# A change to a kernel

A Trainium2 kernel in Tile. Each change is traced through the code before it is run; then its result is given, and at the end why.

## The inputs

From the reference program:

~~~python
D_MODEL = 1024
BATCH = 1
SEQ = 256
DEPTH = 1
D_MIX = D_MODEL
D_A = D_MIX // 2
D_B = D_MIX - D_A
HEAD_CH = 64
N_HEADS_A = D_A // HEAD_CH
N_HEADS_B = D_B // HEAD_CH
CONV_A_WIDTH = 3
CONV_B_WIDTH = 31
D_IN = 3 * D_A + 2 * D_B
N_GROUPS = 4
EXPERTS_PER_GROUP = 8
N_EXPERTS = N_GROUPS * EXPERTS_PER_GROUP
TOP_K_IN_GROUP = 2
D_EXPERT = D_MODEL // 2
EPS = 1e-6
kernel_name = "hybrid_shortconv_conformer_hmoe_encoder"
_drawn_inputs = setup_inputs
def setup_inputs(seed: int = 0) -> dict:
    key = jax.random.key(seed)
    ks = jax.random.split(key, 20)
    f32 = jnp.float32
    nrm = lambda k, shape, scale: jax.random.normal(k, shape, f32) * scale
    L = DEPTH
    return {
        "x": jax.random.normal(ks[0], (BATCH, SEQ, D_MODEL), f32),
        "norm_mix_g": 1.0 + nrm(ks[1], (L, D_MODEL), 0.02),
        "w_in": nrm(ks[2], (L, D_MODEL, D_IN), D_MODEL ** -0.5),
        "conv_a_w": nrm(ks[3], (L, CONV_A_WIDTH, D_A), CONV_A_WIDTH ** -0.5),
        "conv_b_w": nrm(ks[4], (L, CONV_B_WIDTH, D_B), CONV_B_WIDTH ** -0.5),
        "conv_b_bias": nrm(ks[5], (L, D_B), 0.02),
        "ln_b_g": 1.0 + nrm(ks[6], (L, D_B), 0.02),
        "ln_b_b": nrm(ks[7], (L, D_B), 0.02),
        "beta_a": 1.0 + nrm(ks[8], (L, D_A), 0.02),
        "beta_b": 1.0 + nrm(ks[9], (L, D_B), 0.02),
        "w_out": nrm(ks[10], (L, D_MIX, D_MODEL), D_MIX ** -0.5),
        "norm_ffn_g": 1.0 + nrm(ks[11], (L, D_MODEL), 0.02),
        "w_route_group": nrm(ks[12], (L, D_MODEL, N_GROUPS), D_MODEL ** -0.5),
        "b_route_group": nrm(ks[13], (L, N_GROUPS), 0.01),
        "w_route_expert": nrm(ks[14], (L, D_MODEL, N_EXPERTS), D_MODEL ** -0.5),
        "b_route_expert": nrm(ks[15], (L, N_EXPERTS), 0.01),
        "w1": nrm(ks[16], (L, N_EXPERTS, D_MODEL, D_EXPERT), D_MODEL ** -0.5),
        "w3": nrm(ks[17], (L, N_EXPERTS, D_MODEL, D_EXPERT), D_MODEL ** -0.5),
        "w2": nrm(ks[18], (L, N_EXPERTS, D_EXPERT, D_MODEL), D_EXPERT ** -0.5),
        "norm_final_g": 1.0 + nrm(ks[19], (D_MODEL,), 0.02),
    }
def setup_inputs(seed=0):
    import zlib
    import numpy as np
    out = dict(_drawn_inputs(seed))
    spreads = {}
    factors = {'ln_b_g': 3.265,
     'ln_b_b': 3.61,
     'beta_a': 3.465,
     'beta_b': 3.23,
     'norm_ffn_g': 2.863,
     'b_route_group': 8.0,
     'b_route_expert': 4.232,
     'norm_final_g': 2.838}
    for name, (base, spread) in spreads.items():
        noise = np.random.default_rng([zlib.crc32(name.encode()), seed]).standard_normal(out[name].shape)
        drawn = base * np.exp(spread * noise) if base else spread * noise
        out[name] = __import__('jax').numpy.asarray(drawn.astype(out[name].dtype))
    for name, factor in factors.items():
        out[name] = (out[name] * factor).astype(out[name].dtype)
    return out
~~~

## The kernel

This version passes the check below. Lines that stand in the diff are not repeated here, as marked.

~~~python
from contextlib import ExitStack
import concourse.bass as bass
import concourse.tile as tile
from concourse import mybir
from concourse.bass import ds
# ... lines 6 to 11 stand in the diff
AF = mybir.ActivationFunctionType
OP = mybir.AluOpType
AX = mybir.AxisListType
PSUM = bass.MemoryType.PSUM
P = 128
T = 256
D = 1024
KD = D // P
CM = 512
NB = CM // P
E_ALL = 32
GRP = 4
EPG = E_ALL // GRP
F = 512
KF = F // P
CAP = 64
EPS = 1e-6
NEG = -1e30
BIG = 1024.0
RING = 20
WA, WB = 3, 31
HALO = (WB - 1) // 2
@with_exitstack
def encoder_kernel(ctx, tc, x, norm_mix_g, w_in, conv_a_w, conv_b_w, conv_b_bias, ln_b_g, ln_b_b,
                   beta_a, beta_b, w_out, norm_ffn_g, w_route_group, b_route_group,
                   w_route_expert, b_route_expert, w1, w3, w2, norm_final_g, out):
    nc = tc.nc
    PE, V, S, G = nc.tensor, nc.vector, nc.scalar, nc.gpsimd
    ring = ctx.enter_context(tc.tile_pool(name="ring", bufs=RING))
# ... lines 41 to 46 stand in the diff
    COL = {"i": 0, "b": 1, "c": 2, "v": 3, "g": 4}
    for name in "gvcib":
        c0 = COL[name] * CM
# ... lines 50 to 56 stand in the diff
    w2_v = w2[0].rearrange("e (p k) d -> e p k d", k=KF)
    for pr in range(E_ALL // 2):
        for nm, wv, hk in (("w1", w1_v, 4), ("w3", w3_v, 4), ("w2", w2_v, 2)):
            for h in range(2):
# ... lines 61 to 123 stand in the diff
    G.iota(ioe, pattern=[[1, E_ALL]], base=0, channel_multiplier=0, allow_small_or_imprecise_dtypes=True)
    gid = cst.tile([P, GRP, EPG], FT, name="gid")
    G.iota(gid, pattern=[[1, GRP], [0, EPG]], base=0, channel_multiplier=0,
           allow_small_or_imprecise_dtypes=True)
# ... lines 128 to 148 stand in the diff
        for k in range(KD):
            o = pt[k // 2][:, (k % 2) * T + h * P:(k % 2) * T + h * P + P]
            PE.matmul(o, xk[:, k], dg[:, h], start=True, stop=True)
    for k in range(KD):
        o = pt[k // 2][:, (k % 2) * T:(k % 2) * T + T]
        if k % 2:
# ... lines 155 to 357 stand in the diff
    iotab = iota
    def onehot(pr, sc):
        g = wk.tile([P, 2, 2 * CAP], FT, name="gt", bufs=3)
        for h in range(2):
            for e in range(2):
                n = 2 * pr + e
                V.tensor_scalar(g[:, h, e * CAP:(e + 1) * CAP], iotab, pm[:, h, n:n + 1], sc(h, n),
                                op0=OP.is_equal, op1=OP.mult)
        return g
    def gather(pr):
        g = onehot(pr, lambda h, n: r2[:, h:h + 1])
        xg = wk.tile([P, KD, 2 * CAP], FT, name="xg")
        for q in range(2):
            p = ps.tile([P, 4, P], FT, name="gp", tag="mm")
            for k in range(4):
                for h in range(2):
                    xk = x1[:, h].rearrange("p (d k) -> p k d", k=KD)
                    PE.matmul(p[:, k], xk[:, 4 * q + k], g[:, h], start=(h == 0), stop=(h == 1))
            V.tensor_tensor(xg[:, 4 * q:4 * q + 4], p,
                            g2[:, 4 * q:4 * q + 4, None].to_broadcast([P, 4, P]), op=OP.mult)
        return xg
    xgs = {0: gather(0)}
    w12 = cst.tile([P, 2, 2], FT, name="w12")
    pe_ = cst.tile([P, 2, GRP], FT, name="pe_")
    psel = cst.tile([P, 2], FT, name="psel")
    ngm = cst.tile([P, 2], FT, name="ngm")
    nem = cst.tile([P, 2], FT, name="nem")
    V.tensor_scalar(ngm, gm[:, :, 0], -1.0, None, op0=OP.mult)
    V.tensor_scalar(nem, em[:, :, 0], -1.0, None, op0=OP.mult)
    for h in range(2):
        S.activation(pe_[:, h], lg[:, h, 0:GRP], AF.Exp, bias=ngm[:, h:h + 1], accum_out=psel[:, h:h + 1])
        S.activation(w12[:, h], em[:, h, 0:2], AF.Exp, bias=nem[:, h:h + 1])
    wsum = cst.tile([P, 2], FT, name="wsum")
    V.tensor_tensor(wsum, w12[:, :, 0], w12[:, :, 1], op=OP.add)
    V.tensor_tensor(wsum, wsum, psel, op=OP.mult)
# ... lines 393 to 400 stand in the diff
    PE.matmul(cnt, ones_bf, mb[:, 1], start=False, stop=True)
    cmax = cst.tile([P, 1], FT, name="cmax")
    V.tensor_reduce(out=cmax, in_=cnt, axis=AX.X, op=OP.max)
    cint = cst.tile([P, 1], I32, name="cint")
    V.tensor_copy(cint, cmax)
    accm = acc_tiles()
    NP = E_ALL // 2
    def spread(pr):
        g = onehot(pr, lambda h, n: cw[:, h, n:n + 1])
        p = ps.tile([P, 2, P], FT, name="gwp", tag="mm")
        for h in range(2):
            PE.transpose(p[:, h], g[:, h], ident)
        gw = wk.tile([P, 2, P], FT, name="gw")
        S.copy(gw, p)
        return gw
    def hidden(pr):
        xg = xgs.pop(pr)
        hs = []
        for nm in ("w1", "w3"):
            p = ps.tile([P, F], FT, name="ph", tag="h")
            for k in range(KD):
                for e in range(2):
                    w = tiles[nm, 2 * pr + e, k // 4]
                    PE.matmul(p[e * CAP:(e + 1) * CAP], xg[:, k, e * CAP:(e + 1) * CAP], w[:, k % 4],
                              start=(k == 0), stop=(k == KD - 1))
            hs.append(p)
            if nm == "w1":
                sl = wk.tile([P, F], FT, name="sl", bufs=1)
                S.activation(sl, p, AF.Silu)
        a = wk.tile([P, F], FT, name="a")
        V.tensor_tensor(a, hs[1], sl, op=OP.mult)
        return a
    def turn(a):
        p = ps.tile([P, KF, P], FT, name="tp", tag="mm")
        ak = a.rearrange("p (f k) -> p k f", k=KF)
        for k in range(KF):
            PE.transpose(p[:, k], ak[:, k], ident)
        at = wk.tile([P, KF, P], FT, name="at")
        V.tensor_copy(at, p)
        return at
    def down(pr, at):
        ys = []
        for nh in range(2):
            p = ps.tile([P, 512], FT, name="yp", tag="mm")
            for k in range(KF):
                for e in range(2):
                    w = tiles["w2", 2 * pr + e, k // 2]
                    PE.matmul(p[e * CAP:(e + 1) * CAP], at[:, k, e * CAP:(e + 1) * CAP],
                              w[:, k % 2, nh * 512:(nh + 1) * 512], start=(k == 0), stop=(k == KF - 1))
            ysb = wk.tile([P, 512], FT, name="ysb", bufs=3)
            S.copy(ysb, p)
            ys.append(ysb)
        return ys
    def combine(pr, gw, ys):
        for h in range(2):
            for nh in range(2):
                PE.matmul(accm[h][nh], gw[:, h], ys[nh], start=(pr == 0), stop=(pr == NP - 1))
    def general():
        top = nc.values_load(cint[0:1, 0:1], min_val=0, max_val=T)
        with tc.If(top > CAP):
            cr = wk.tile([P, 2, E_ALL], FT, name="cr", bufs=1)
            V.tensor_scalar(cr, pm, float(CAP), None, op0=OP.is_ge)
            V.tensor_tensor(cr, cr, cw, op=OP.mult)
            cr2 = wk.tile([P, 2, E_ALL], FT, name="cr2", bufs=1)
            tT = ring.tile([P, KD, T], FT, name="tT", tag="wt")
            dg2 = wk.tile([P, 2, P], FT, name="dg2", bufs=1)
            for h in range(2):
                V.tensor_scalar(dg2[:, h], ident, r2[:, h:h + 1], None, op0=OP.mult)
                xk = x1[:, h].rearrange("p (d k) -> p k d", k=KD)
                for k in range(KD):
                    p = ps.tile([P, P], FT, name="ftp", tag="mm")
                    PE.matmul(p, xk[:, k], dg2[:, h], start=True, stop=True)
                    V.tensor_scalar(tT[:, k, h * P:(h + 1) * P], p, g2[:, k:k + 1], None, op0=OP.mult)
            with tc.For_i(0, E_ALL) as e:
                def fetch(wv, k, n):
                    ts = []
                    for h in range(2):
                        t = ring.tile([P, 2048], FT, name="ft", tag="wt")
                        tv = t.rearrange("p (a b) -> p a b", b=n)
                        nc.sync.dma_start(out=tv, in_=wv[ds(e, 1)][0][:, h * (k // 2):(h + 1) * (k // 2), :])
                        ts.append(tv)
                    return ts
                f1 = fetch(w1_v, KD, F)
                f3 = fetch(w3_v, KD, F)
                f2 = fetch(w2_v, KF, D)
                for h in range(2):
                    hs = []
                    for f in (f1, f3):
                        p = ps.tile([P, F], FT, name="fh", tag="h")
                        for k in range(KD):
                            PE.matmul(p, tT[:, k, h * P:(h + 1) * P], f[k // 4][:, k % 4],
                                      start=(k == 0), stop=(k == KD - 1))
                        hs.append(p)
                    sl = wk.tile([P, F], FT, name="sl", bufs=1)
                    S.activation(sl, hs[0], AF.Silu)
                    a = wk.tile([P, F], FT, name="a")
                    V.scalar_tensor_tensor(a, hs[1], cr[:, h, 0:1], sl, op0=OP.mult, op1=OP.mult)
                    at = turn(a)
                    for nh in range(2):
                        p = ps.tile([P, 512], FT, name="fy", tag="mm")
                        for k in range(KF):
                            PE.matmul(p, at[:, k], f2[k // 2][:, k % 2, nh * 512:(nh + 1) * 512],
                                      start=(k == 0), stop=(k == KF - 1))
                        sl_ = slice(nh * 512, (nh + 1) * 512)
                        V.tensor_tensor(x1[:, h, sl_], p, x1[:, h, sl_], op=OP.add)
                V.tensor_copy(cr2[:, :, 0:E_ALL - 1], cr[:, :, 1:E_ALL])
                V.tensor_copy(cr[:, :, 0:E_ALL - 1], cr2[:, :, 0:E_ALL - 1])
# ... lines 508 to 514 stand in the diff
            gfrow = ring.tile([P, 2048], FT, name="gfrow", tag="wt")[0:1, 0:D]
            S.dma_start(out=gfrow, in_=norm_final_g.rearrange("(o d) -> o d", o=1))
            gfb = ring.tile([P, 2048], FT, name="gfb", tag="wt")[:, 0:D]
            for nh in range(2):
# ... lines 519 to 530 stand in the diff
    combine(*prev)
    ov = out[0].rearrange("(h p) d -> p h d", p=P)
    for h in range(2):
        for nh in range(2):
            sl = slice(nh * 512, (nh + 1) * 512)
            V.tensor_tensor(x1[:, h, sl], accm[h][nh], x1[:, h, sl], op=OP.add)
        jk = wk.tile([P, KD, 2 * CAP], FT, name="xg")
        S.activation(jk.rearrange("p a b -> p (a b)"), x1[:, h], AF.Square, accum_out=ss[:, h:h + 1])
        S.activation(r2[:, h:h + 1], ss[:, h:h + 1], AF.Sqrt, bias=epst, scale=1.0 / D)
        V.reciprocal(r2[:, h:h + 1], r2[:, h:h + 1])
        V.scalar_tensor_tensor(x1[:, h], x1[:, h], r2[:, h:h + 1], gfb, op0=OP.mult, op1=OP.mult)
        nc.sync.dma_start(out=ov[:, h], in_=x1[:, h])
_INS = ["x", "norm_mix_g", "w_in", "conv_a_w", "conv_b_w", "conv_b_bias", "ln_b_g", "ln_b_b",
        "beta_a", "beta_b", "w_out", "norm_ffn_g", "w_route_group", "b_route_group",
        "w_route_expert", "b_route_expert", "w1", "w3", "w2", "norm_final_g"]
_OUTS = [((1, 256, 1024), "float32")]
def kernel(**inputs):
    import numpy as _np
    import concourse.bacc as _bacc
    import concourse.tile as _tile
    from concourse.bass_utils import run_bass_kernel_spmd as _run
    nc = _bacc.Bacc("TRN2", target_bir_lowering=False, num_devices=1)
    arrays, args = {}, []
    for name in _INS:
        a = _np.ascontiguousarray(inputs[name])
        arrays[f"in_{name}_dram"] = a
        args.append(nc.dram_tensor(f"in_{name}_dram", a.shape, mybir.dt.from_np(a.dtype), kind="ExternalInput").ap())
    for i, (shape, dtype) in enumerate(_OUTS):
        dt = mybir.dt.from_np(_np.dtype(dtype))
        args.append(nc.dram_tensor(f"out_{i}_dram", shape, dt, kind="ExternalOutput").ap())
    with _tile.TileContext(nc) as tc:
        encoder_kernel(tc, *args)
    r = _run(nc, [arrays], core_ids=[0])
    got = tuple(r.results[0][f"out_{i}_dram"] for i in range(len(_OUTS)))
    return got[0]
~~~

## The check

Each version is built for the chip and then run in the instruction-level simulator with its race detector on. The run must end, and the outputs must be finite and agree with the reference within bounds. A version can fail by a data race, a semaphore race, a deadlock, NaN or inf, wrong values, a read of memory that it has not written, or a refusal by the build. The simulator fills memory that was never written with NaN and refuses most reads of bytes that still belong to an earlier tile. Tile gives a tile its slot at its first write; tiles of one tag take their slots in the order in which the code first writes them, while other ready work may be reordered; a deadlock over slots is found when the kernel is built. The race detector takes semaphore waits and drains, with what follows from them, as order. Queue order serves between TensorE's matmuls and transposes, except in the row-tile case below; on another engine it does not order a compute instruction's write after an earlier compute instruction's read, whatever the distance. It also counts as data races, when nothing orders them, two engines on one PSUM bank and 32-partition quadrant, reads included; two matmuls from different row tiles of one tiling mode into one bank and quadrant; and two Pool instructions in which different Q7 cores both read or both write the same 16 partitions, the cores being counted from each operand's start partition. A wait on an engine's compute instruction covers its earlier compute instructions. Most reads of SBUF or PSUM bytes last written under another tensor's name are refused, padding included.

## Change 1, to the kernel above

~~~diff
--- before.py
+++ after.py
@@ -6,6 +6,7 @@
 from concourse.masks import make_identity
 from concourse._compat import with_exitstack
 FT = mybir.dt.float32
+FR = mybir.dt.float32r
 BF = mybir.dt.bfloat16
 I32 = mybir.dt.int32
 U32 = mybir.dt.uint32
@@ -41,6 +42,9 @@
     cst = ctx.enter_context(tc.tile_pool(name="cst", bufs=1))
     pacc = ctx.enter_context(tc.tile_pool(name="pacc", bufs=1, space=PSUM))
     ps = ctx.enter_context(tc.tile_pool(name="ps", bufs=2, space=PSUM))
+    mixctx = ExitStack()
+    mx = mixctx.enter_context(tc.tile_pool(name="mx", bufs=1))
+    mx2 = mixctx.enter_context(tc.tile_pool(name="mx2", bufs=2))
     ctx.enter_context(tc.manual_schedule())
     stream = []
     w_in_v = w_in[0].rearrange("(p k) c -> p k c", k=KD)
@@ -50,7 +54,7 @@
         for h in range(2):
             stream.append((("in", name, h), w_in_v[:, 4 * h:4 * h + 4, c0:c0 + CM]))
     w_out_v = w_out[0].rearrange("(b p) d -> p b d", p=P)
-    for j in (2, 3, 0, 1):
+    for j in range(4):
         stream.append((("out", j), w_out_v[:, 2 * j:2 * j + 2, :]))
     w1_v = w1[0].rearrange("e (p k) f -> e p k f", k=KD)
     w3_v = w3[0].rearrange("e (p k) f -> e p k f", k=KD)
@@ -61,63 +65,68 @@
                 for e in (2 * pr, 2 * pr + 1):
                     stream.append(((nm, e, h), wv[e][:, hk * h:hk * (h + 1), :]))
     tiles = {}
-    state = {"next": 0}
-    def load(n=1):
-        for _ in range(n):
-            i = state["next"]
-            if i >= len(stream):
-                return
-            key, src = stream[i]
-            t = ring.tile([P, 2048], FT, name="wt", tag="wt")
-            a = src.shape[1]
-            tv = t.rearrange("p (a b) -> p a b", a=a)
+    live = {"n": 0, "next": 0}
+    def slot(dt=FT, name="wt"):
+        live["n"] += 1
+        assert live["n"] <= RING
+        return ring.tile([P, 2048], dt, name=name, tag="wt")
+    def done(n):
+        live["n"] -= n
+    def fill(upto=None):
+        while live["n"] < RING and live["next"] < (len(stream) if upto is None else upto):
+            key, src = stream[live["next"]]
+            tv = slot().rearrange("p (a b) -> p a b", a=src.shape[1])
             nc.sync.dma_start(out=tv, in_=src)
             tiles[key] = tv
-            state["next"] += 1
+            live["next"] += 1
     x1 = cst.tile([P, 2, D], FT, name="x1")
     xv = x[0].rearrange("(h p) d -> p h d", p=P)
     nc.sync.dma_start(out=x1[:, 0], in_=xv[:, 0])
     nc.sync.dma_start(out=x1[:, 1], in_=xv[:, 1])
-    load(RING)
-    mixctx = ExitStack()
-    mx = mixctx.enter_context(tc.tile_pool(name="mx", bufs=1))
-    mx2 = mixctx.enter_context(tc.tile_pool(name="mx2", bufs=2))
+    fill(14)
     NPR = WB + WA + 5
     R_B, R_A, R_BIAS, R_LG, R_LB, R_BA, R_BB = 0, WB, WB + WA, WB + WA + 1, WB + WA + 2, WB + WA + 3, WB + WA + 4
-    prow = mx.tile([NPR, CM], FT, name="prow")
-    S.dma_start(out=prow[0:WB], in_=conv_b_w[0])
-    S.dma_start(out=prow[R_A:R_A + WA], in_=conv_a_w[0])
-    for r, a in ((R_BIAS, conv_b_bias), (R_LG, ln_b_g), (R_LB, ln_b_b), (R_BA, beta_a), (R_BB, beta_b)):
-        S.dma_start(out=prow[r:r + 1], in_=a)
-    g1 = cst.tile([P, KD], FT, name="g1")
-    S.dma_start(out=g1, in_=norm_mix_g.rearrange("o (p k) -> (o p) k", k=KD))
-    g2 = cst.tile([P, KD], FT, name="g2")
-    S.dma_start(out=g2, in_=norm_ffn_g.rearrange("o (p k) -> (o p) k", k=KD))
-    NR = GRP + E_ALL
-    wr = cst.tile([P, KD, NR], FT, name="wr")
-    S.dma_start(out=wr[:, :, 0:GRP], in_=w_route_group[0].rearrange("(p k) r -> p k r", k=KD))
-    S.dma_start(out=wr[:, :, GRP:NR], in_=w_route_expert[0].rearrange("(p k) r -> p k r", k=KD))
-    brow = cst.tile([1, NR], FT, name="brow")
-    S.dma_start(out=brow[:, 0:GRP], in_=b_route_group)
-    S.dma_start(out=brow[:, GRP:NR], in_=b_route_expert)
     ident = cst.tile([P, P], FT, name="ident")
     make_identity(nc, ident)
+    g1 = cst.tile([P, KD], FT, name="g1")
+    G.dma_start(out=g1, in_=norm_mix_g.rearrange("o (p k) -> (o p) k", k=KD))
+    prow = mx.tile([NPR, CM], FT, name="prow", tag="prow")
+    G.dma_start(out=prow[0:WB], in_=conv_b_w[0])
+    for r, a in ((R_BIAS, conv_b_bias), (R_LG, ln_b_g), (R_LB, ln_b_b), (R_BA, beta_a), (R_BB, beta_b)):
+        G.dma_start(out=prow[r:r + 1], in_=a)
+    G.dma_start(out=prow[R_A:R_A + WA], in_=conv_a_w[0])
+    g2 = cst.tile([P, KD], FT, name="g2")
+    G.dma_start(out=g2, in_=norm_ffn_g.rearrange("o (p k) -> (o p) k", k=KD))
+    g2r = mx.tile([KD, P], FT, name="g2r")
+    G.dma_start(out=g2r, in_=norm_ffn_g.rearrange("o (k p) -> (o k) p", k=KD))
+    NR = 8 + E_ALL
+    wr = cst.tile([P, KD, NR], FT, name="wr")
+    V.memset(wr[:, :, GRP:8], 0.0)
+    G.dma_start(out=wr[:, :, 0:GRP], in_=w_route_group[0].rearrange("(k p) r -> p k r", k=KD))
+    G.dma_start(out=wr[:, :, 8:NR], in_=w_route_expert[0].rearrange("(k p) r -> p k r", k=KD))
+    brow = cst.tile([1, NR], FT, name="brow")
+    V.memset(brow[:, GRP:8], NEG)
+    G.dma_start(out=brow[:, 0:GRP], in_=b_route_group)
+    G.dma_start(out=brow[:, 8:NR], in_=b_route_expert)
     epst = cst.tile([P, 1], FT, name="epst")
     V.memset(epst, EPS)
     onesd = cst.tile([P, P], FT, name="onesd")
     V.memset(onesd, 1.0 / CM)
-    headm = cst.tile([P, P], FT, name="headm")
-    V.memset(headm, 0.0)
+    hsel = cst.tile([P, 2], FT, name="hsel")
+    V.memset(hsel, 0.0)
     for a in range(2):
-        V.memset(headm[64 * a:64 * a + 64, 64 * a:64 * a + 64], 1.0 / 64.0)
+        V.memset(hsel[64 * a:64 * a + 64, a:a + 1], 1.0 / 64.0)
     onerow = cst.tile([1, P], FT, name="onerow")
     V.memset(onerow, 1.0)
+    ones_bf = cst.tile([P, P], BF, name="ones_bf")
+    V.memset(ones_bf, 1.0)
+    ub = mx.tile([P, NB, T + 2 * HALO], FT, name="ub", tag="ub")
+    V.memset(ub[:, :, 0:HALO], 0.0)
+    V.memset(ub[:, :, T + HALO:], 0.0)
     tri = cst.tile([P, P], BF, name="tri")
     G.memset(tri, 1.0)
     G.affine_select(out=tri, in_=tri, compare_op=OP.is_gt, fill=0.0, base=0,
                     pattern=[[1, P]], channel_multiplier=-1)
-    ones_bf = cst.tile([P, P], BF, name="ones_bf")
-    V.memset(ones_bf, 1.0)
     iota = cst.tile([P, CAP], FT, name="iota")
     G.iota(iota, pattern=[[1, CAP]], base=0, channel_multiplier=0, allow_small_or_imprecise_dtypes=True)
     ioe = cst.tile([P, E_ALL], FT, name="ioe")
@@ -128,21 +137,18 @@
     def acc_tiles():
         return [[pacc.tile([P, 512], FT, name=f"acc{a}{b}", tag=f"acc{a}{b}") for b in range(2)]
                 for a in range(2)]
+    hT = mx.tile([P, KD, T], FT, name="hT", tag="hT")
+    junk = hT.rearrange("p k t -> p (k t)")
     ss = cst.tile([P, 2], FT, name="ss")
     r1 = cst.tile([P, 2], FT, name="r1")
-    dg = mx.tile([P, 2, P], FT, name="dg")
-    hT = mx.tile([P, KD, T], FT, name="hT", tag="hT")
+    dg = mx2.tile([P, 2, P], FT, name="dg", tag="sg")
+    S.activation(junk[:, 0:D], x1[:, 0], AF.Square, accum_out=ss[:, 0:1])
+    V.scalar_tensor_tensor(junk[:, D:], x1[:, 1], 1.0, x1[:, 1], op0=OP.mult, op1=OP.mult,
+                           accum_out=ss[:, 1:2])
     for h in range(2):
-        S.activation(hT.rearrange("p k t -> p (k t)")[:, h * D:(h + 1) * D], x1[:, h], AF.Square,
-                     accum_out=ss[:, h:h + 1])
         S.activation(r1[:, h:h + 1], ss[:, h:h + 1], AF.Sqrt, bias=epst, scale=1.0 / D)
         V.reciprocal(r1[:, h:h + 1], r1[:, h:h + 1])
         V.tensor_scalar(dg[:, h], ident, r1[:, h:h + 1], None, op0=OP.mult)
-    prm = cst.tile([P, NB, NPR], FT, name="prm")
-    pp = ps.tile([P, NB, NPR], FT, name="pp", tag="mm")
-    for b in range(NB):
-        PE.transpose(pp[:, b, :], prow[:, b * P:(b + 1) * P], ident[:NPR, :NPR])
-    S.copy(prm, pp)
     pt = [t for row in acc_tiles() for t in row]
     for h in range(2):
         xk = x1[:, h].rearrange("p (d k) -> p k d", k=KD)
@@ -155,203 +161,291 @@
             S.mul(hT[:, k], o, g1[:, k:k + 1])
         else:
             V.tensor_scalar(hT[:, k], o, g1[:, k:k + 1], None, op0=OP.mult)
+    prm = cst.tile([P, NB, NPR], FT, name="prm")
+    pp = ps.tile([P, NB, NPR], FT, name="pp", tag="mm")
+    for b in range(NB):
+        PE.transpose(pp[:, b, :], prow[:, b * P:(b + 1) * P], ident[:NPR, :NPR])
+    V.tensor_copy(prm, pp)
+    xhi = slot(FR, "xhi").rearrange("p (k t) -> p k t", k=KD)
+    xlo = slot(FR, "xlo").rearrange("p (k t) -> p k t", k=KD)
+    hi, lo = {}, {}
+    def split_x():
+        S.copy(xhi, hT)
+        G.tensor_tensor(xlo, hT, xhi.bitcast(FT), op=OP.subtract)
+    def split_w(key):
+        w = tiles[key]
+        h_ = slot(FR, "whi").rearrange("p (a b) -> p a b", a=w.shape[1])
+        S.copy(h_, w)
+        hi[key] = h_
+    def split_lo(key, eng):
+        w = tiles.pop(key)
+        l_ = slot(FR, "wlo").rearrange("p (a b) -> p a b", a=w.shape[1])
+        eng.tensor_tensor(l_, w, hi[key].bitcast(FT), op=OP.subtract)
+        lo[key] = l_
+        done(1)
+    NPJ = [0]
+    def pj_tile():
+        NPJ[0] += 1
+        return ps.tile([P, T], FT, name="pj", tag=("h", "mm")[NPJ[0] % 2])
     def proj(name, b):
-        p = ps.tile([P, T], FT, name="pj", tag="h")
+        p = pj_tile()
+        bs = slice(b * P, (b + 1) * P)
+        if ("in", name, 0) not in hi:
+            for k in range(KD):
+                w = tiles["in", name, k // 4]
+                PE.matmul(p, w[:, k % 4, bs], hT[:, k], start=(k == 0), stop=(k == KD - 1))
+            return p
         for k in range(KD):
-            w = tiles["in", name, k // 4]
-            PE.matmul(p, w[:, k % 4, b * P:(b + 1) * P], hT[:, k], start=(k == 0), stop=(k == KD - 1))
+            w = hi["in", name, k // 4][:, k % 4, bs]
+            PE.matmul(p, w, xhi[:, k], start=(k == 0), stop=False)
+            PE.matmul(p, w, xlo[:, k], start=False, stop=False)
+        for k in range(KD):
+            w = lo["in", name, k // 4][:, k % 4, bs]
+            PE.matmul(p, w, xhi[:, k], start=False, stop=(k == KD - 1))
         return p
-    ub = mx.tile([P, NB, T + 2 * HALO], FT, name="ub")
-    G.memset(ub[:, :, 0:HALO], 0.0)
-    G.memset(ub[:, :, T + HALO:], 0.0)
     y = mx.tile([P, 2 * NB, T], FT, name="y")
     vb = y[:, NB:, :]
+    cacc = [pacc.tile([P, 512], FT, name=f"ca{b}", tag=f"acc0{b}") for b in range(2)]
+    ready = [False] * NB
     def conv_b():
         for b in range(NB):
+            a = cacc[b // 2][:, (b % 2) * T:(b % 2) * T + T]
             w = lambda j: prm[:, b, R_B + j:R_B + j + 1]
             while not ready[b]:
                 yield False
-            V.tensor_scalar(vb[:, b], ub[:, b, 0:T], w(0), prm[:, b, R_BIAS:R_BIAS + 1],
+            V.tensor_scalar(a, ub[:, b, 0:T], w(0), prm[:, b, R_BIAS:R_BIAS + 1],
                             op0=OP.mult, op1=OP.add)
             yield True
             for j in range(1, WB):
-                V.scalar_tensor_tensor(vb[:, b], ub[:, b, j:j + T], w(j), vb[:, b], op0=OP.mult, op1=OP.add)
+                V.scalar_tensor_tensor(vb[:, b] if j == WB - 1 else a, ub[:, b, j:j + T], w(j), a,
+                                       op0=OP.mult, op1=OP.add)
                 yield True
-    ready = [False] * NB
     taps = conv_b()
     def run_taps(n):
         for _ in range(n):
             if next(taps, False) is False:
                 return
-    sgs = {}
-    def gate(b):
+    def gate_val(b):
         p = proj("g", b)
         sg = mx2.tile([P, T], FT, name="sg")
         S.activation(sg, p, AF.Sigmoid)
-        sgs[b] = sg
-    def val(b):
         p = proj("v", b)
-        V.tensor_tensor(ub[:, b, HALO:HALO + T], p, sgs.pop(b), op=OP.mult)
+        V.tensor_tensor(ub[:, b, HALO:HALO + T], p, sg, op=OP.mult)
         ready[b] = True
-    for b2 in range(2):
-        gate(2 * b2)
-        run_taps(12)
-        gate(2 * b2 + 1)
-        run_taps(12)
-        val(2 * b2)
-        run_taps(12)
-        val(2 * b2 + 1)
-        run_taps(10)
-    load(4)
-    def head_stats(blk):
-        sq = mx2.tile([P, T], FT, name="sq")
-        S.activation(sq, y[:, blk], AF.Square)
-        p = ps.tile([P, T], FT, name="hs", tag="mm")
-        PE.matmul(p, headm, sq, start=True, stop=True)
-        return p
-    def head_scale(blk, p, row):
-        rt = mx2.tile([P, T], FT, name="rt")
-        S.activation(rt, p, AF.Sqrt, bias=epst)
-        V.reciprocal(rt, rt)
-        b = blk % NB
-        V.scalar_tensor_tensor(y[:, blk], y[:, blk], prm[:, b, row:row + 1], rt, op0=OP.mult, op1=OP.mult)
-    def a_block(b):
-        p = proj("c", b)
-        ca = mx2.tile([P, T], FT, name="ca", tag="sg")
-        S.copy(ca, p)
-        run_taps(8)
+    gate_val(0)
+    run_taps(17)
+    split_x()
+    gate_val(1)
+    run_taps(17)
+    split_w(("in", "c", 0))
+    split_lo(("in", "c", 0), G)
+    split_w(("in", "c", 1))
+    split_lo(("in", "c", 1), G)
+    gate_val(2)
+    run_taps(17)
+    gate_val(3)
+    done(4)
+    run_taps(200)
+    ca = mx.tile([P, NB, T], FT, name="ca", tag="hT")
+    def tmp():
+        return mx2.tile([P, T], FT, name="tmp", bufs=3)
+    def a_mid(b):
         p = proj("i", b)
+        ai = tmp()
+        S.copy(ai, p)
         ua = mx2.tile([P, T + 2], FT, name="ua")
         G.memset(ua[:, 0:1], 0.0)
         G.memset(ua[:, T + 1:], 0.0)
-        V.tensor_tensor(ua[:, 1:T + 1], p, ca, op=OP.mult)
-        w = lambda j: prm[:, b, R_A + j:R_A + j + 1]
-        V.tensor_scalar(y[:, b], ua[:, 0:T], w(0), None, op0=OP.mult)
-        for j in (1, 2):
-            V.scalar_tensor_tensor(y[:, b], ua[:, j:j + T], w(j), y[:, b], op0=OP.mult, op1=OP.add)
-        run_taps(8)
+        G.tensor_tensor(ua[:, 1:T + 1], ai, ca[:, b], op=OP.mult)
+        ts = []
+        for j in range(WA):
+            t = y[:, b] if j == 0 else tmp()
+            S.mul(t, ua[:, j:j + T], prm[:, b, R_A + j:R_A + j + 1])
+            if j:
+                G.tensor_tensor(y[:, b], y[:, b], t, op=OP.add)
+    def a_out(b):
         p = proj("b", b)
-        V.tensor_tensor(y[:, b], p, y[:, b], op=OP.mult)
-        run_taps(8)
-    def ln_b():
-        mu = ps.tile([P, T], FT, name="mu", tag="mm")
-        for b in range(NB):
-            PE.matmul(mu, onesd, vb[:, b], start=(b == 0), stop=(b == NB - 1))
-        for b in range(NB):
-            V.tensor_tensor(vb[:, b], vb[:, b], mu, op=OP.subtract)
-        va = ps.tile([P, T], FT, name="va", tag="mm")
+        t = tmp()
+        S.copy(t, p)
+        G.tensor_tensor(y[:, b], y[:, b], t, op=OP.mult)
+    split_w(("in", "i", 0))
+    split_lo(("in", "i", 0), G)
+    split_w(("in", "i", 1))
+    split_lo(("in", "i", 1), G)
+    fill()
+    for b in range(NB):
+        p = proj("c", b)
+        S.copy(ca[:, b], p)
+    done(4)
+    split_w(("in", "b", 0))
+    split_lo(("in", "b", 0), G)
+    split_w(("in", "b", 1))
+    split_lo(("in", "b", 1), G)
+    fill()
+    for b in range(NB):
+        a_mid(b)
+    done(4)
+    for j in range(2):
+        split_w(("out", j))
+        split_lo(("out", j), G)
+    fill()
+    for b in range(NB):
+        a_out(b)
+    done(6)
+    for j in range(2, 4):
+        split_w(("out", j))
+        split_lo(("out", j), G)
+    def head_stats(g0, eng):
+        p = ps.tile([P, 2, 8], FT, name="hs", tag="mm")
         for b in range(NB):
             sq = mx2.tile([P, T], FT, name="sq")
-            S.activation(sq, vb[:, b], AF.Square)
-            PE.matmul(va, onesd, sq, start=(b == 0), stop=(b == NB - 1))
-        rt = mx2.tile([P, T], FT, name="rt")
-        S.activation(rt, va, AF.Sqrt, bias=epst)
-        V.reciprocal(rt, rt)
-        for b in range(NB):
-            V.tensor_tensor(vb[:, b], vb[:, b], rt, op=OP.mult)
-            S.activation(vb[:, b], vb[:, b], AF.Silu, bias=prm[:, b, R_LB:R_LB + 1],
-                         scale=prm[:, b, R_LG:R_LG + 1])
-    a_block(0)
-    a_block(1)
-    a_block(2)
-    while next(taps, False):
-        pass
-    pc = proj("c", 3)
-    ca3 = mx2.tile([P, T], FT, name="ca", tag="sg")
-    S.copy(ca3, pc)
-    ln_b()
-    pi = proj("i", 3)
-    ua = mx2.tile([P, T + 2], FT, name="ua")
-    G.memset(ua[:, 0:1], 0.0)
-    G.memset(ua[:, T + 1:], 0.0)
-    V.tensor_tensor(ua[:, 1:T + 1], pi, ca3, op=OP.mult)
-    w = lambda j: prm[:, 3, R_A + j:R_A + j + 1]
-    V.tensor_scalar(y[:, 3], ua[:, 0:T], w(0), None, op0=OP.mult)
-    for j in (1, 2):
-        V.scalar_tensor_tensor(y[:, 3], ua[:, j:j + T], w(j), y[:, 3], op0=OP.mult, op1=OP.add)
-    pb = proj("b", 3)
-    V.tensor_tensor(y[:, 3], pb, y[:, 3], op=OP.mult)
-    load(6)
-    for blk in (4, 5, 6, 7, 0, 1, 2, 3):
-        head_scale(blk, head_stats(blk), R_BB if blk >= NB else R_BA)
+            S.activation(sq, y[:, g0 + b], AF.Square)
+            for h in range(2):
+                PE.matmul(p[:, h, 2 * b:2 * b + 2], sq[:, h * P:(h + 1) * P], hsel, start=True, stop=True)
+        rs = mx2.tile([P, 2, 8], FT, name="rs")
+        S.activation(rs, p, AF.Sqrt, bias=epst)
+        V.reciprocal(rs, rs)
+        rx = mx.tile([P, 2, 8, 64], FT, name="rx", tag="ub")
+        eng.tensor_copy(rx, rs[:, :, :, None].to_broadcast([P, 2, 8, 64]))
+        return rx
+    yhi = slot(FR, "yhi").rearrange("p (b t) -> p b t", b=2 * NB)
+    ylo = slot(FR, "ylo").rearrange("p (b t) -> p b t", b=2 * NB)
+    fill()
+    def head_scale(g0, rs, row):
+        for b2 in range(2):
+            p = ps.tile([P, 2, T], FT, name="hb", tag="h")
+            for b in range(2):
+                for h in range(2):
+                    c = 2 * (2 * b2 + b)
+                    PE.transpose(p[:, b, h * P:(h + 1) * P],
+                                 rs[:, h, c:c + 2].rearrange("p a b -> p (a b)"), ident)
+            for b in range(2):
+                n = 2 * b2 + b
+                yb = y[:, g0 + n]
+                V.scalar_tensor_tensor(yb, yb, prm[:, n, row:row + 1], p[:, b], op0=OP.mult, op1=OP.mult)
+                S.copy(yhi[:, g0 + n], yb)
+                V.tensor_tensor(ylo[:, g0 + n], yb, yhi[:, g0 + n].bitcast(FT), op=OP.subtract)
     accs = acc_tiles()
-    first, last = (4, 5, 6, 7), (0, 1, 2, 3)
     def oproj(blk, h, nh, st, sp):
-        w = tiles["out", blk // 2]
-        PE.matmul(accs[h][nh], y[:, blk, h * P:(h + 1) * P], w[:, blk % 2, nh * 512:(nh + 1) * 512],
-                  start=st, stop=sp)
-    for blk in first:
+        o = accs[h][nh]
+        ts_ = slice(h * P, (h + 1) * P)
+        cs = slice(nh * 512, (nh + 1) * 512)
+        wh = hi["out", blk // 2][:, blk % 2, cs]
+        wl = lo["out", blk // 2][:, blk % 2, cs]
+        PE.matmul(o, yhi[:, blk, ts_], wh, start=st, stop=False)
+        PE.matmul(o, yhi[:, blk, ts_], wl, start=False, stop=False)
+        PE.matmul(o, ylo[:, blk, ts_], wh, start=False, stop=sp)
+    def oproj_a(blk):
         for h in range(2):
             for nh in range(2):
-                oproj(blk, h, nh, blk == first[0], False)
-    V.tensor_tensor(wr, wr, g2[:, :, None].to_broadcast([P, KD, NR]), op=OP.mult)
+                oproj(blk, h, nh, blk == 0, False)
+    mu = ps.tile([P, T], FT, name="mu", tag="mm")
+    for b in range(NB):
+        PE.matmul(mu, onesd, vb[:, b], start=(b == 0), stop=(b == NB - 1))
+    V.tensor_tensor(vb, vb, mu[:, None, :].to_broadcast([P, NB, T]), op=OP.subtract)
+    rsa = head_stats(0, G)
+    va = ps.tile([P, 2], FT, name="va", tag="mm")
+    sqs = ca
+    for b in range(NB):
+        S.activation(sqs[:, b], vb[:, b], AF.Square)
+    for h in range(2):
+        for b in range(NB):
+            PE.matmul(va[:, h:h + 1], sqs[:, b, h * P:(h + 1) * P], onesd[:, 0:1], start=(b == 0), stop=(b == NB - 1))
+    rv = mx2.tile([P, 2], FT, name="rv")
+    S.activation(rv, va, AF.Sqrt, bias=epst)
+    V.reciprocal(rv, rv)
+    prv = ps.tile([P, T], FT, name="prv", tag="mm")
+    for h in range(2):
+        PE.transpose(prv[:, h * P:(h + 1) * P], rv[:, h:h + 1].to_broadcast([P, P]), ident)
+    for b in range(NB):
+        V.tensor_tensor(vb[:, b], vb[:, b], prv, op=OP.mult)
+        S.activation(vb[:, b], vb[:, b], AF.Silu, bias=prm[:, b, R_LB:R_LB + 1],
+                     scale=prm[:, b, R_LG:R_LG + 1])
+    head_scale(0, rsa, R_BA)
+    oproj_a(0)
+    oproj_a(1)
+    rsb = head_stats(NB, V)
+    oproj_a(2)
+    oproj_a(3)
+    done(4)
+    head_scale(NB, rsb, R_BB)
+    fill()
+    pg = ps.tile([P, KD], FT, name="pg", tag="mm")
+    PE.transpose(pg, g2r, ident[:KD, :KD])
+    V.tensor_tensor(wr, wr, pg[:, :, None].to_broadcast([P, KD, NR]), op=OP.mult)
     bb = cst.tile([P, NR], FT, name="bb")
     pbb = ps.tile([P, NR], FT, name="pbb", tag="mm")
     PE.matmul(pbb, onerow, brow, start=True, stop=True)
     S.copy(bb, pbb)
     r2 = cst.tile([P, 2], FT, name="r2")
+    s4 = cst.tile([P, 2, 2], FT, name="s4")
     xT = mx.tile([P, KD, T], FT, name="xT", tag="hT")
     lg = cst.tile([P, 2, NR], FT, name="lg")
-    for h in range(2):
-        for blk in last:
-            for nh in range(2):
-                oproj(blk, h, nh, False, blk == last[-1])
-        for nh in range(2):
-            sl = slice(nh * 512, (nh + 1) * 512)
-            V.tensor_tensor(x1[:, h, sl], accs[h][nh], x1[:, h, sl], op=OP.add)
-        S.activation(ub.rearrange("p b t -> p (b t)")[:, 0:D], x1[:, h], AF.Square, accum_out=ss[:, h:h + 1])
+    def residual(h, nh):
+        sl = slice(nh * 512, (nh + 1) * 512)
+        V.tensor_tensor(x1[:, h, sl], accs[h][nh], x1[:, h, sl], op=OP.add)
+        jk = mx.tile([P, 512], FT, name="jk1", tag="prow")
+        S.activation(jk, x1[:, h, sl], AF.Square,
+                     accum_out=s4[:, h, nh:nh + 1])
+    def logits(h, nh):
+        p = ps.tile([P, 4, P], FT, name="xtp", tag="h")
+        for k in range(4):
+            PE.transpose(p[:, k], x1[:, h, (4 * nh + k) * P:(4 * nh + k + 1) * P], ident)
+        hs = slice(h * P, (h + 1) * P)
+        V.tensor_copy(xT[:, 4 * nh:4 * nh + 4, hs], p)
+        if nh == 0:
+            pls[h] = ps.tile([P, NR], FT, name="pl", tag="mm")
+        for k in range(4 * nh, 4 * nh + 4):
+            PE.matmul(pls[h], xT[:, k, hs], wr[:, k], start=(k == 0), stop=(k == KD - 1))
+    def finish(h):
+        V.tensor_tensor(ss[:, h:h + 1], s4[:, h, 0:1], s4[:, h, 1:2], op=OP.add)
         S.activation(r2[:, h:h + 1], ss[:, h:h + 1], AF.Sqrt, bias=epst, scale=1.0 / D)
         V.reciprocal(r2[:, h:h + 1], r2[:, h:h + 1])
-    load(4)
-    for h in range(2):
-        xk = x1[:, h].rearrange("p (d k) -> p k d", k=KD)
-        for q in range(2):
-            p = ps.tile([P, 4, P], FT, name="xtp", tag="h")
-            for k in range(4):
-                PE.transpose(p[:, k], xk[:, 4 * q + k], ident)
-            if q:
-                S.copy(xT[:, 4 * q:4 * q + 4, h * P:(h + 1) * P], p)
-            else:
-                V.tensor_copy(xT[:, 4 * q:4 * q + 4, h * P:(h + 1) * P], p)
-        pl = ps.tile([P, NR], FT, name="pl", tag="mm")
-        for k in range(KD):
-            PE.matmul(pl, xT[:, k, h * P:(h + 1) * P], wr[:, k], start=(k == 0), stop=(k == KD - 1))
-        V.scalar_tensor_tensor(lg[:, h], pl, r2[:, h:h + 1], bb, op0=OP.mult, op1=OP.add)
-    gl = cst.tile([P, 2, 8], FT, name="gl")
-    V.memset(gl, NEG)
-    V.tensor_copy(gl[:, :, 0:GRP], lg[:, :, 0:GRP])
+        V.scalar_tensor_tensor(lg[:, h], pls[h], r2[:, h:h + 1], bb, op0=OP.mult, op1=OP.add)
+    pls = {}
+    for h, nh in ((0, 0), (0, 1), (1, 0), (1, 1)):
+        for blk in range(NB, 2 * NB):
+            oproj(blk, h, nh, False, blk == 2 * NB - 1)
+        residual(h, nh)
+        if (h, nh) == (0, 1):
+            logits(0, 0)
+        if (h, nh) == (1, 0):
+            logits(0, 1)
+            finish(0)
+        if (h, nh) == (1, 1):
+            logits(1, 0)
+    done(6)
+    logits(1, 1)
+    finish(1)
+    fill()
     gm = cst.tile([P, 2, 8], FT, name="gm")
     gi = cst.tile([P, 2, 8], U32, name="gi")
-    for h in range(2):
-        V.max(gm[:, h], gl[:, h])
-        V.max_index(gi[:, h], gm[:, h], gl[:, h])
     gf = cst.tile([P, 2], FT, name="gf")
-    V.tensor_copy(gf, gi[:, :, 0])
     le = cst.tile([P, 2, E_ALL], FT, name="le")
     gidf = gid.rearrange("p a b -> p (a b)")
-    for h in range(2):
-        V.tensor_scalar(le[:, h], gidf, gf[:, h:h + 1], NEG, op0=OP.not_equal, op1=OP.mult)
-    V.tensor_tensor(le, le, lg[:, :, GRP:NR], op=OP.add)
     em = cst.tile([P, 2, 8], FT, name="em")
     ei = cst.tile([P, 2, 8], U32, name="ei")
+    ef = cst.tile([P, 2, 2], FT, name="ef")
+    m1 = cst.tile([P, 2, E_ALL], FT, name="m1")
+    m2 = cst.tile([P, 2, E_ALL], FT, name="m2")
+    mb = cst.tile([P, 2, E_ALL], BF, name="mb")
+    pm = cst.tile([P, 2, E_ALL], FT, name="pm")
     for h in range(2):
+        V.max(gm[:, h], lg[:, h, 0:8])
+        V.max_index(gi[:, h], gm[:, h], lg[:, h, 0:8])
+        V.tensor_copy(gf[:, h:h + 1], gi[:, h, 0:1])
+        V.tensor_scalar(le[:, h], gidf, gf[:, h:h + 1], NEG, op0=OP.not_equal, op1=OP.mult)
+        V.tensor_tensor(le[:, h], le[:, h], lg[:, h, 8:NR], op=OP.add)
         V.max(em[:, h], le[:, h])
         V.max_index(ei[:, h], em[:, h], le[:, h])
-    ef = cst.tile([P, 2, 2], FT, name="ef")
-    V.tensor_copy(ef, ei[:, :, 0:2])
-    m1 = cst.tile([P, 2, E_ALL], FT, name="m1")
-    m2 = cst.tile([P, 2, E_ALL], FT, name="m2")
-    ioeb = ioe[:, None, :].to_broadcast([P, 2, E_ALL])
-    V.tensor_tensor(m1, ioeb, ef[:, :, 0:1].to_broadcast([P, 2, E_ALL]), op=OP.is_equal)
-    V.tensor_tensor(m2, ioeb, ef[:, :, 1:2].to_broadcast([P, 2, E_ALL]), op=OP.is_equal)
-    mb = cst.tile([P, 2, E_ALL], BF, name="mb")
-    V.tensor_tensor(mb, m1, m2, op=OP.add)
+        V.tensor_copy(ef[:, h], ei[:, h, 0:2])
+        V.tensor_scalar(m1[:, h], ioe, ef[:, h, 0:1], None, op0=OP.is_equal)
+        V.scalar_tensor_tensor(mb[:, h], ioe, ef[:, h, 1:2], m1[:, h], op0=OP.is_equal, op1=OP.add)
+        V.tensor_scalar(pm[:, h], mb[:, h], -BIG, BIG, op0=OP.mult, op1=OP.add)
     pos = ps.tile([P, 2, E_ALL], FT, name="pos", tag="mm")
     PE.matmul(pos[:, 0], tri, mb[:, 0], start=True, stop=True)
     PE.matmul(pos[:, 1], ones_bf, mb[:, 0], start=True, stop=False)
     PE.matmul(pos[:, 1], tri, mb[:, 1], start=False, stop=True)
-    pm = cst.tile([P, 2, E_ALL], FT, name="pm")
-    V.tensor_scalar(pm, mb, -BIG, BIG, op0=OP.mult, op1=OP.add)
     V.tensor_tensor(pm, pos, pm, op=OP.add)
     mixctx.close()
     wk = ctx.enter_context(tc.tile_pool(name="wk", bufs=2))
@@ -393,8 +487,9 @@
     V.reciprocal(wsum, wsum)
     cw = cst.tile([P, 2, E_ALL], FT, name="cw")
     V.tensor_tensor(w12, w12, wsum[:, :, None].to_broadcast([P, 2, 2]), op=OP.mult)
+    V.tensor_tensor(m2, mb, m1, op=OP.subtract)
+    V.tensor_tensor(m2, m2, w12[:, :, 1:2].to_broadcast([P, 2, E_ALL]), op=OP.mult)
     V.tensor_tensor(m1, m1, w12[:, :, 0:1].to_broadcast([P, 2, E_ALL]), op=OP.mult)
-    V.tensor_tensor(m2, m2, w12[:, :, 1:2].to_broadcast([P, 2, E_ALL]), op=OP.mult)
     V.tensor_tensor(cw, m1, m2, op=OP.add)
     cnt = ps.tile([P, E_ALL], FT, name="cnt", tag="mm")
     PE.matmul(cnt, ones_bf, mb[:, 0], start=True, stop=False)
@@ -508,7 +603,12 @@
     prev = None
     for pr in range(NP):
         a = hidden(pr)
-        load(8)
+        done(8)
+        fill()
+        if prev is not None:
+            combine(*prev)
+        gw = spread(pr)
+        at = turn(a)
         if pr + 1 < NP:
             xgs[pr + 1] = gather(pr + 1)
         if pr == NP - 1:
@@ -519,12 +619,9 @@
                 p = ps.tile([P, 512], FT, name="gfp", tag="mm")
                 PE.matmul(p, onerow, gfrow[:, nh * 512:(nh + 1) * 512], start=True, stop=True)
                 S.copy(gfb[:, nh * 512:(nh + 1) * 512], p)
-        gw = spread(pr)
-        at = turn(a)
-        if prev is not None:
-            combine(*prev)
         ys = down(pr, at)
-        load(4)
+        done(4)
+        fill()
         prev = (pr, gw, ys)
         if pr == NP - 2:
             general()
~~~

### Trace

1. Hunks in order.
- `FR` (float32r) is added.
- `mx` and `mx2` open before the manual schedule.
- The `out` stream is loaded in plain order.
- `load` becomes `slot/done/fill` with a live count against `RING` = 20.
- Parameter DMAs move to `G`; `NR` becomes 40; `hsel`, `g2r` and the `V.memset` pads are new.
- The first norm is split over S and V; `dg` takes tag `sg`; `prm` moves later.
- The projections c, i, b use hi/lo pairs in ring slots; g and v stay fp32.
- The convolution accumulates in PSUM (`cacc`, tags `acc00`/`acc01`); branch a moves to S and G.
- Head and layer statistics become token-major and are transposed back; `oproj` uses three float32r products.
- The router is pipelined per half and uses `lg[:, h, 0:8]`; `m2` moves later; the expert loop is reordered.

2. Ring count, by hand. `fill(14)` gives live 14: ten `in` halves and four `out`. `xhi`, `xlo` make 16. c0: 17, 18, `done(1)` 17; c1: 18, 19, 18. After `gate_val(3)`, `done(4)` gives 14. The i halves: 16, 15, then 17, 16; `fill()` 20. After the c projections `done(4)` 16; the b halves: 18, 17, then 19, 18; `fill()` 20. After `a_mid`, `done(4)` 16; out 0 and 1: peak 19, end 18; `fill()` 20. `done(6)` (b pairs plus `xhi`, `xlo`) 14; out 2 and 3 end at 16; `yhi`, `ylo` 18; `fill()` 20. After `oproj_a(3)`, `done(4)` 16, later 20; `done(6)` 14, then 20. The assert never fires.

3. Does each `done` follow the last read in code? `done(4)` after `oproj_a(3)`: blocks 0..3 use `blk // 2` = 0, 1, and all four are issued. `done(6)` before `logits(1, 1)`: the loop has run `oproj` over 4..7 for all four (h, nh), so `out` 2, 3, `yhi` and `ylo` are finished. `yhi` gets its slot after the DMAs of the preceding `fill()`, but the count already reserved it. No later first write needs a slot whose release lies behind it.

4. Expert loop. Live 20 on entry; pair 0 uses 12 tiles: `done(8)` after `hidden`, fill 8, `done(4)` after `down`, fill 4. A middle pair repeats this. At pair 14 the stream is spent and only pair 15's 12 tiles remain; `general()` needs `tT` and six `ft`, 19 in all. At pair 15 `gfrow` and `gfb` add two to four. `combine(*prev)` now precedes `spread` and `down`, so `gw` (2) and `ysb` (3) wait on less than before.

5. PSUM. Four `acc` banks, plus tags `h` and `mm` at two each, make eight. `acc00` goes `pt`, `cacc`, `accs`, `accm`, each first written after the earlier one's last read. Convolution taps: 17, then 14 finish b=0 and 3 start b=1, then 17 more; `run_taps(200)` covers the remaining 73 of 124. Only V touches `cacc`; each tap has `ub` in SBUF and `a` in PSUM, so one PSUM tensor input.

6. Could `pls[0]` be blocked in `mm`? It is written at (0, 1) and read by `finish(0)` at (1, 0); between them only `h` and `acc` tiles are used. `pls[1]` takes the other slot. In `va` the group h=0 closes before h=1 clears the bank's bits, and in `hs` every matmul is a whole group, so the first-matmul clearing that the Trainium skill's PSUM page describes destroys no partial sum.

7. Shared SBUF tags. `hT` → `ca` → `xT`: the g/v projections and `split_x` read `hT` before `ca` is written; `sqs` reuses `ca` after `a_mid`; `xT` comes after `va`. `ub` → `rx`: all taps are issued first, and the second `rx` follows `head_scale(0, ...)`. `rx` is 4096 bytes in a 4576-byte slot and wholly written before it is read. `jk1` in `prow`'s slot is only written. `dg` in `sg` is wholly written.

8. Space, in bytes per partition. Ring 163840. `mx`: 2048 + 4576 + 512 + 8192 + 8192 = 23520. `mx2`: sg 2048, ua 2112, sq 2048, rs 128, rv 64, tmp 3072 = 9472. `cst`: x1 8192, wr 1280, prm 640, ident, onesd and onerow 1536, the rest about 3900, near 15552. Total about 212384. The SBUF page of the Trainium skill gives 224 − 16, about 208 KiB. It fits by about 450 bytes; the same sum for the old version is about 212030. `wk` later takes about 31232, under the 32992 freed.

9. Layout. `wr` is now `(k p)` and `logits` transposes contiguous 128-column blocks, so row k·128+p agrees. `pg[p, k]` is `norm_ffn_g[k*128+p]` through `g2r`; `gather` keeps `g2` with its `(p k)` view. Logit columns 4..7 are 0·r2 + (−1e30), finite, so the maximum picks among four groups. `le` and `8:NR` agree. `m2` is now `mb − m1`, exact for 0 and 1, and is formed before `m1` is scaled.

10. Head statistics. `sq[:, tokens]` as stationary and `hsel` as moving give [token, 2] means; column 2b+a, repeated 64 times and transposed, lands on channel 64a+j. `p` is [P, 2, 256], one bank. `prv` puts `rv[j]` in column j on every partition. Correct.

11. Operands. Every G tensor op has SBUF operands starting at partition 0, so Q7 cores meet only their own partitions. Every float32r matmul has both operands float32r, written as float32r by S, G or V. hi·hi + hi·lo + lo·hi drops only lo·lo. The new `accum_out` on `V.scalar_tensor_tensor` is meant as a sum; the Trainium skill does not say which operation that accumulator folds with, so some doubt stays.

12. Races. DMA pieces and memsets of `wr`, `brow`, `prow` touch disjoint bytes. S and V share banks in the `pt` evacuation, which Tile orders per bank. K=8 and K=39 transposes each use one row position and their own bank.

13. Weighing: no fault was followed to a failure. The riskiest new access is the ring reuse by hi/lo tiles, closed by `assert live["n"] <= RING` with `done` placed after the last reads. What remains are the tight space total and the float32r and accumulator forms. The forecast is a pass.

Verdict before the run: it passes the check (chance of passing: 80 in 100).

### Result

The version passed the check.

## Why change 1 passed

A near version deadlocked:

~~~text
DeadlockException: Deadlock detected!
Tile tT_3198 (needed by I-3193, BassTileConditionalBlock from kernel.py::551) is waiting for a slot of tag 'wt' of pool 'ring' (bufs=20); only 16 of that tag's slots are held (by wt_2993, wt_2995, wt_2997, wt_2999, wt_3001, wt_3003, wt_3005, wt_3007, wt_3078, wt_3080, wt_3082, wt_3084, wt_3124, wt_3126, wt_3128, wt_3130), but this control-flow block can't start until as many are free as its body uses.
If the tiles on a line above must be live at the same time, raise bufs= for their tag or give some of them another tag.
  line 654, in kernel: with _tile.TileContext(nc) as tc:
~~~

From that version to this one (the hunks that bear on the fault; 7 others are left out):

~~~diff
--- before.py
+++ after.py
@@ -608,6 +612,4 @@
         if pr + 1 < NP:
             xgs[pr + 1] = gather(pr + 1)
-        if pr == NP - 2:
-            general()
         if pr == NP - 1:
             gfrow = ring.tile([P, 2048], FT, name="gfrow", tag="wt")[0:1, 0:D]
@@ -622,4 +624,6 @@
         fill()
         prev = (pr, gw, ys)
+        if pr == NP - 2:
+            general()
     combine(*prev)
     ov = out[0].rearrange("(h p) d -> p h d", p=P)
~~~

The easiest place to break is `general()` in the expert loop. Its tiles come from `ring.tile(...)` directly, not through `slot()`, so `assert live["n"] <= RING` does not count them. It needs seven slots of tag `wt`: `tT`, plus two `ft` from each of three `fetch` calls.

At pair 14, `hidden` releases eight tiles and `fill()` loads the last four of the stream. Pair 14's four w2 tiles and pair 15's twelve are then held: 16 of 20, four free. The near version called `general()` there, before `down(pr, at)`. The message shows exactly this: `tT_3198` waits, "only 16 of that tag's slots are held", and the block "can't start until as many are free as its body uses". The last rule comes from the message. It applies although the `tc.If` branch might not be taken at run time. The w2 tiles could be released only after `down`, which stood behind the block.

Here `general()` follows `ys = down(pr, at)`, the last reader of those four. Twelve remain held, eight are free and seven are needed. The `fill()` before it loads nothing, because the stream is spent. The build stopped in the near version, so no program reached a chip.

The trace in hindsight. The forecast was right. Step 4 decided it: pair 15's twelve tiles plus `tT` and six `ft` give 19 of 20, and the message's 16 held tiles confirm the count four tiles earlier.

Step 4 is false in one clause: "`ysb` (3) wait on less than before". `combine(*prev)` already preceded `down` in the old loop, and `gw` did not gain either: in both loops the `combine` that frees its slot stands in the previous iteration.

Step 1 says too much in "Head and layer statistics become token-major". Of the layer statistics only the variance does: `mu` is still formed by `PE.matmul(mu, onesd, vb[:, b], ...)`, with tokens in the free dimension, as in the old `ln_b`.

Step 13 credits `assert live["n"] <= RING`, but that assert does not count `general()`'s seven tiles; the call's place after `down` protects them.

The pass settles for the check the space total of 212384 against about 208 KiB, the float32r forms and the `accum_out` on `V.scalar_tensor_tensor`. `make_identity`, whose body is not printed, was taken on trust.

To carry over. When a loop body that feeds a slot ring is reordered around a control-flow block, add the tiles held at that point to all the tiles of that tag the block's body uses, including those taken outside the kernel's own counter. Check that the last readers of the tiles to be freed stand before the block.
